# A change to a kernel

A Trainium2 kernel in Tile for eight cores. Each change is traced through the code before it is run; then its result is given, and at the end why.

## The inputs

From the reference program:

~~~python
D_MODEL = 1024
BATCH = 1
SEQ = 512
DEPTH = 1
N_HEADS = 8
HEAD_DIM = 64
ATTN_WIDTH = N_HEADS * HEAD_DIM
MOBA_BLOCK = 256
MOBA_TOPK = 3
Q_CHUNK = 128
POOL_WINDOWS = (2, 4, 8, 16)
N_POOL_GROUPS = len(POOL_WINDOWS)
POOL_WIDTH = D_MODEL // 2
POOL_GROUP_IN = POOL_WIDTH // N_POOL_GROUPS
POOL_GROUP_OUT = D_MODEL // N_POOL_GROUPS
N_BRANCHES = 2
IN_PROJ_WIDTH = 3 * ATTN_WIDTH + POOL_WIDTH + N_BRANCHES * D_MODEL
N_EXPERT_GROUPS = 4
EXPERTS_PER_GROUP = 8
N_EXPERTS = N_EXPERT_GROUPS * EXPERTS_PER_GROUP
TOP_K_INNER = 2
EXPERT_HIDDEN = 256
N_ADA = 6
EPS = 1e-6
kernel_name = "hybrid_moba_pool_hiermoe_adaln"
_drawn_inputs = setup_float32
def setup_float32(seed: int = 0) -> dict:
    key = jax.random.key(0)
    ks = jax.random.split(key, 24)
    f32 = jnp.float32
    L, D = DEPTH, D_MODEL
    def nrm(k, shape, s):
        return jax.random.normal(k, shape, f32) * s
    return {
        "x": nrm(ks[0], (BATCH, SEQ, D), 1.0),
        "c": nrm(ks[1], (BATCH, D), 1.0),
        "w_ada": nrm(ks[2], (L, D, N_ADA * D), 0.5 * D ** -0.5),
        "b_ada": nrm(ks[3], (L, N_ADA * D), 0.01),
        "norm1": 1.0 + nrm(ks[4], (L, D), 0.05),
        "w_in": nrm(ks[5], (L, D, IN_PROJ_WIDTH), D ** -0.5),
        "q_norm": 1.0 + nrm(ks[6], (L, HEAD_DIM), 0.05),
        "k_norm": 1.0 + nrm(ks[7], (L, HEAD_DIM), 0.05),
        "w_attn_up": nrm(ks[8], (L, ATTN_WIDTH, D), ATTN_WIDTH ** -0.5),
        "w_pool": nrm(ks[9], (L, N_POOL_GROUPS, POOL_GROUP_IN, POOL_GROUP_OUT), POOL_GROUP_IN ** -0.5),
        "pool_scale": 1.0 + nrm(ks[10], (L, D), 0.1),
        "w_out": nrm(ks[11], (L, D, D), D ** -0.5),
        "norm2": 1.0 + nrm(ks[12], (L, D), 0.05),
        "w_router_g": nrm(ks[13], (L, D, N_EXPERT_GROUPS), D ** -0.5),
        "b_router_g": nrm(ks[14], (L, N_EXPERT_GROUPS), 0.01),
        "w_router_e": nrm(ks[15], (L, D, N_EXPERTS), D ** -0.5),
        "b_router_e": nrm(ks[16], (L, N_EXPERTS), 0.01),
        "w1": nrm(ks[17], (L, N_EXPERT_GROUPS, EXPERTS_PER_GROUP, D, EXPERT_HIDDEN), D ** -0.5),
        "w3": nrm(ks[18], (L, N_EXPERT_GROUPS, EXPERTS_PER_GROUP, D, EXPERT_HIDDEN), D ** -0.5),
        "w2": nrm(ks[19], (L, N_EXPERT_GROUPS, EXPERTS_PER_GROUP, EXPERT_HIDDEN, D), EXPERT_HIDDEN ** -0.5),
    }
def setup_float32(seed=0):
    import zlib
    import numpy as np
    out = dict(_drawn_inputs(seed))
    spreads = {}
    factors = {'b_ada': 4.5,
     'norm1': 5.324,
     'q_norm': 8.0,
     'k_norm': 8.0,
     'pool_scale': 3.319,
     'norm2': 3.939,
     'b_router_g': 8.0,
     'b_router_e': 8.0}
    for name, (base, spread) in spreads.items():
        noise = np.random.default_rng([zlib.crc32(name.encode()), seed]).standard_normal(out[name].shape)
        drawn = base * np.exp(spread * noise) if base else spread * noise
        out[name] = __import__('jax').numpy.asarray(drawn.astype(out[name].dtype))
    for name, factor in factors.items():
        out[name] = (out[name] * factor).astype(out[name].dtype)
    return out
def setup_inputs():
    return {k: jnp.asarray(v).astype(jnp.bfloat16) for k, v in setup_float32(0).items()}
~~~

## The kernel

This version passes the check below. Parts that the changes do not touch are left out, as marked.

~~~python
import numpy as np
import ml_dtypes
from concourse import mybir
import concourse.bass as bass
F = mybir.dt.float32
BF = mybir.dt.bfloat16
FR = mybir.dt.float32r
H = mybir.dt.float16
ET = mybir.EngineType
U32 = mybir.dt.uint32
ALU = mybir.AluOpType
ACT = mybir.ActivationFunctionType
AX = mybir.AxisListType
ALL = [list(range(8))]
EIGHT = ("core_a", "core_b", "hbm")
EPS = 1e-6
NEG = -1e30
SLOTS = 64
def input_shard_spec():
    grp = ("core_a", "core_b")
    return {
        "w_ada": (None, EIGHT, None),
        "c": (None, EIGHT),
        "w_pool": (None, grp, None, "hbm"),
        "w1": (None, grp, "hbm", None, None),
        "w3": (None, grp, "hbm", None, None),
        "w2": (None, grp, "hbm", None, None),
    }
# ... lines 29 to 56 left out
def kernel(tc, ins, outs):
    nc = tc.nc
    cbn, cfn, tabn = _consts()
    cb_d = nc.inline_tensor(cbn, name="kc_cb")
    cf_d = nc.inline_tensor(cfn, name="kc_cf")
    tab_d = nc.inline_tensor(tabn, name="kc_tab")
    with tc.sbuf_pool(name="sb", bufs=1) as sb, tc.psum_pool(name="ps", bufs=8) as pp, \
            tc.sbuf_pool(name="mx", bufs=1) as mxp:
        _body(tc, ins, outs, sb, pp, mxp, cb_d, cf_d, tab_d)
def _body(tc, ins, outs, sb, pp, mxp, cb_d, cf_d, tab_d):
    nc = tc.nc
    V, S, G, T, SY = nc.vector, nc.scalar, nc.gpsimd, nc.tensor, nc.sync
    out = outs[0]
    HAND = {ET.PE, ET.Activation, ET.DVE, ET.SP, ET.Pool}
    def st(shape, dt, name, **kw):
        return sb.tile(shape, dt, name=name, **kw)
    def after(a, b):
        tc.add_manual_dep(a.ins, b.ins.name,
                          mybir.DependencyInfo(mybir.DependencyClass.Sync, mybir.DependencyReason.DATA), reason="pace")
    def bank(shape=(128, 512), dt=F, name="bank"):
        return pp.tile(list(shape), dt, name=name, tag="b")
    def bcast(dst, src, pattern, n=None):
        kw = {"repeat": pattern} if " S p" not in pattern.split("->")[0] and "S" not in pattern.split("->")[0] else {"rearrange": pattern}
        with tc.collective(replica_groups=ALL, shared_outs=[dst], sems=1) as cc:
            (recv,) = cc.sems
            inc = cc.remote_dma_broadcast_einops(dst, src, remote_sem=recv, **kw)
            cc.wait_inc(recv, inc, acquire=[dst])
    def warm(n, src, d=None):
        d = d or bank(name="warm")
        for i in range(n):
            T.matmul(d[:], src[:, 0:128], src[:, 0:512], start=True, stop=True)
    ROW = [128, 8, 64]
    kept = {}
    with tc.manual_schedule(engines=HAND):
        pools = _early(**locals())
    _dense(nc, tc, V, S, G, T, SY, st, mxp, bank, bcast, **kept)
    for p in pools:
        p.__exit__(None, None, None)
def _early(tc, ins, outs, sb, pp, mxp, cb_d, cf_d, tab_d, nc, V, S, G, T, SY, out, HAND, st, after, bank, bcast, ROW, warm, kept):
    ea = tc.sbuf_pool(name="ea", bufs=1)
    eap = ea.__enter__()
    e1 = tc.sbuf_pool(name="e1", bufs=1)
    e1p = e1.__enter__()
    def et(shape, dt, name, **kw):
        return eap.tile(shape, dt, name=name, **kw)
    S.preload_act_table_set("natural_log_exp_and_others")
    zero = e1p.tile([128, 512], BF, name="zero", offset=16384)
# ... lines 104 to 108 left out
    wada = e1p.tile([128, 2048], BF, name="wada", offset=0)
# ... lines 110 to 113 left out
    xt = e1p.tile([128, 4, 1024], BF, name="xt", offset=4096)
    for i in range(4):
        SY.dma_start(out=xt[:, i, :], in_=ins["x"][0, i * 128:(i + 1) * 128, :])
    eva = st([128, 8, 16], F, "eva")
    evb = st([128, 8, 32], F, "evb")
    ada_cc = tc.collective(replica_groups=ALL, shared_outs=[eva[:]], sems=1)
    cc = ada_cc.__enter__()
    G.dma_start(out=vecs[0:48, :], in_=ins["b_ada"][0, :].rearrange("(a b) -> a b", b=128))
    G.dma_start(out=vecs[48:56, :], in_=ins["norm1"][0, :].rearrange("(a b) -> a b", b=128))
# ... lines 123 to 134 left out
    V.memset(epsc[:], EPS)
    onesf = et([128, 128], F, "onesf")
    V.memset(onesf[:], 1.0)
    hb = e1p.tile([128, 128], F, name="hb", offset=24576)
    V.memset(hb[:], 0.0)
# ... lines 140 to 143 left out
    V.tensor_copy(onesH[:], hb[:])
    V.tensor_copy(ones1[:], onesf[:, 0:2])
    p32 = et([128, 528], F, "p32")
    sbt = et([128, 528], F, "sbt")
    V.memset(p32[:, 0:16], 0.0)
    th = st([128, 1], F, "th")
    S.activation(th[:], ccol[:], ACT.Exp, scale=-1.0)
    V.tensor_scalar(th[:], th[:], 1.0, None, op0=ALU.add)
    V.reciprocal(th[:], th[:])
    ca = st([128, 1], F, "ca")
    V.tensor_tensor(ca[:], th[:], ccol[:], op=ALU.mult)
    chl = st([128, 2], BF, "chl")
    V.tensor_copy(chl[:, 0:1], ca[:])
    V.tensor_tensor(chl[:, 1:2], ca[:], chl[:, 0:1], op=ALU.subtract)
    mod = st([128, 48], F, "mod")
    def ada_mm(wada, c0, c1, nm):
        n = c1 - c0
        ps = bank((128, n, 2), F, "adaps")
        for j in range(n):
            T.matmul(ps[:, j, :], wada[:, j * 128:(j + 1) * 128], chl[:], start=True, stop=True)
        return ps
    def ada_sum(ps, nm):
        part = st([128, ps.shape[1]], F, "part" + nm)
        return part, V.tensor_reduce(part[:], ps[:], axis=AX.X, op=ALU.add)
    def ada_recv(every, c0, c1):
        red = V.tensor_reduce(mod[:, c0:c1], every[:].rearrange("p r f -> p f r"), axis=AX.X, op=ALU.add)
        V.tensor_tensor(mod[:, c0:c1], mod[:, c0:c1], badaT[:, c0:c1], op=ALU.add)
        return red
    tpid = T.partition_id()
    wb = bank(name="warm")
    warm(8, zero, wb)
    adaa = ada_mm(wada, 0, 16, "a")
    parta, reda = ada_sum(adaa, "a")
    inc = cc.remote_dma_broadcast_einops(eva[:], parta[:], remote_sem=cc.sems[0], repeat="R p f -> S p R f")
    cc.wait_inc(cc.sems[0], inc, acquire=[eva[:]])
    ada_cc.__exit__(None, None, None)
    win = et([128, 8, 320], BF, "win")
    wi = ins["w_in"]
    def load_win(off, idx, n, o):
        return SY.dma_start(out=win[:, :, o:o + n], in_=wi[0, :, bass.ds(idx * n + off, n)].rearrange("(k p) n -> p k n", p=128))
    after(load_win(0, pid, 64, 0), reda)
    load_win(512, pid, 64, 64)
    load_win(1024, pid, 64, 128)
    load_win(1536, p2, 128, 192)
    wg = et([128, 8, 256], FR, "wg")
    gpre = et([128, 2, 512], F, "gpre")
    wgb = gpre[:].bitcast(BF)
    for q in range(2):
        SY.dma_start(out=wgb[:, q, :].rearrange("p (k n) -> p k n", k=8),
                     in_=wi[0, :, bass.ds(pid * 128 + 2048 + 1024 * q, 128)].rearrange("(k p) n -> p k n", p=128))
    tab = st([128, 24], F, "tab")
    SY.dma_start(out=tab[:], in_=tab_d[bass.ds(pid, 1), :].broadcast_to([128, 24]))
    wpl = st([128, 128], BF, "wpl")
    SY.dma_start(out=wpl[:], in_=ins["w_pool"][0, 0, :, :])
    psb = st([128, 1], BF, "psb")
    SY.dma_start(out=psb[:], in_=ins["pool_scale"][0, bass.ds(pid * 128, 128)].rearrange("(p o) -> p o", o=1))
    xo = e1p.tile([64, 1024], BF, name="xo", offset=24576)
    SY.dma_start(out=xo[:], in_=ins["x"][0, bass.ds(pid * 64, 64), :])
    wadb = e1p.tile([128, 4096], BF, name="wadb", offset=16384)
    for i in range(4):
        SY.dma_start(out=wadb[:, i * 1024:1024 + i * 1024], in_=ins["w_ada"][0, :, 2048 + i * 1024:3072 + i * 1024])
    wup = mxp.tile([128, 8, 1024], BF, name="wup", offset=0)
    upv = ins["w_attn_up"][0, :, :].rearrange("(h d) n -> d h n", d=64)
# ... lines 207 to 216 left out
    wout = mxp.tile([128, 8, 1024], BF, name="wout", offset=16384)
    wov = ins["w_out"][0, :, :].rearrange("(k p) n -> p k n", p=128)
    for i in range(8):
        for h in range(2):
            SY.dma_start(out=wout[:, i, 512 * h:512 * h + 512], in_=wov[:, i, 512 * h:512 * h + 512])
    cf = st([128, 322], F, "cf")
    SY.dma_start(out=cf[:], in_=cf_d[:, :])
    vps = [bank((128, 64), BF, "vps") for _ in range(2)]
    wb2 = bank(name="warm")
    xps = [bank((128, 2, 512), BF, "xp") for _ in range(4)]
    warm(3, wada, wb2)
    for i in range(4):
        for k in range(8):
            T.transpose(xps[k // 2][:, k % 2, i * 128:(i + 1) * 128], xt[:, i, k * 128:(k + 1) * 128], ident)
        if i == 1:
            T.transpose(vps[0][:, 0:56], vecs[:], ident[0:56, 0:56])
            warm(1, xt[:, 0, :], wb2)
        if i == 2:
            warm(2, xt[:, 0, :], wb2)
    warm(2, xt[:, 0, :], wb2)
    T.transpose(vps[1][:, 0:9], vecs2[:], ident[0:9, 0:9])
    warm(2, xt[:, 0, :], wb2)
    ssq = st([128, 4], F, "ssq")
    junk = e1p.tile([128, 1024], BF, name="junk", offset=12288)
    junk2 = e1p.tile([128, 1024], BF, name="junk2", offset=14336)
# ... lines 242 to 248 left out
    A1 = st([128, 8], F, "A1")
    V.scalar_tensor_tensor(A1[:], mod[:, 8:16], 1.0, n1T, op0=ALU.add, op1=ALU.mult)
    V.scalar_tensor_tensor(junk2[:], xt[:, 3, :], 1.0, xt[:, 3, :], op0=ALU.mult, op1=ALU.mult, accum_out=ssq[:, 3:4])
    V.tensor_copy(vt[:, 56:65], vps[1][:, 0:9])
# ... lines 253 to 256 left out
    hl = et([128, 8, 512], BF, "hl")
    B1 = st([128, 8, 2], BF, "B1")
    B1g = st([128, 8, 2], FR, "B1g")
    hr = {}
    def widen(eng, k):
        hr[k] = e1p.tile([128, 512], FR, name="hr%d" % k, offset=2048 * ORD.index(k))
        eng.tensor_tensor(hr[k][:], hh[:, k, :], hl[:, k, :], op=ALU.add)
    rc = st([128, 12], F, "rc")
    rc2 = st([128, 2, 12], BF, "rc2")
    lnr = st([128, 4], F, "lnr")
    qk = bank(name="qk")
    pz = bank(name="pz")
    zbp = None
    rcT = et([24, 128], BF, "rcT")
    rsb = et([128, 512], F, "rsb")
    rib = et([128, 512], F, "rib")
    zb = st([128, 4], F, "zb")
    def zcol(ps, o, k, parts):
        for h in parts:
            T.matmul(ps[:], win[:, k, o:o + 128], h[:, k, :], start=(k == 0 and h is hh), stop=(k == 7 and h is hl),
                     skip_group_check=True)
    def zshift(g, o, n):
        for k in range(8):
            T.matmul(zbp[0:n, g, :], win[:, k, o:o + n], B1[:, k, :], start=(k == 0), stop=(k == 7))
        V.tensor_reduce(zb[0:n, g:g + 1], zbp[0:n, g, :], axis=AX.X, op=ALU.add)
    def rows(dst, r0):
        for i in range(4):
            T.matmul(dst[:, i * 128:(i + 1) * 128], sel24[:, r0 + i:r0 + i + 1].to_broadcast([24, 128]), rcT[:], start=True, stop=True)
    vz = bank((128, 4, 64), F, "vz")
    ORD = (0, 2, 4, 6, 1, 3, 5, 7)
    def vcol(k):
        for h in (hh, hl):
            for i in range(4):
                T.matmul(vz[:, i, :], h[:, k, i * 128:(i + 1) * 128], win[:, k, 128:192], start=(k == 0 and i == 0 and h is hh),
                         stop=(k == 7 and h is hl), skip_group_check=True)
    def hi(ps, o, k):
        T.matmul(ps[:], win[:, k, o:o + 128], hh[:, k, :], start=(k == 0), stop=False, skip_group_check=True)
    def lo(ps, o, k):
        T.matmul(ps[:], win[:, k, o:o + 128], hl[:, k, :], start=False, stop=(k == 7), skip_group_check=True)
    for ki, k in enumerate(ORD):
        xk = xps[k // 2][:, k % 2, :]
        S.activation(hh[:, k, :], xk, ACT.Copy, scale=A1[:, k:k + 1])
        if ki in (2, 5):
            xf = e1p.tile([128, 512], F, name="xf%d" % ki, offset={2: 12288, 5: 14336}[ki])
            S.activation(xf[:], xk, ACT.Copy, scale=A1[:, k:k + 1])
            G.tensor_tensor(hl[:, k, :], xf[:], hh[:, k, :], op=ALU.subtract)
            if ki == 2:
                widen(G, ORD[0])
# ... lines 305 to 309 left out
        else:
            V.scalar_tensor_tensor(hl[:, k, :], xk, A1[:, k:k + 1], hh[:, k, :], op0=ALU.mult, op1=ALU.subtract)
        hi(qk, 0, k)
        if ki > 0:
# ... lines 314 to 318 left out
        if ki == 7:
            S.copy(rcT[:], rps[:])
            for q in range(2):
                S.copy(wg[:, :, q * 128:(q + 1) * 128], wgb[:, q, :].rearrange("p (k n) -> p k n", k=8))
        if ki == 3:
            S.activation(lnr[:], ssq[:], ACT.Ln, scale=1.0 / 1024, bias=epsc[:, 0:1])
            S.activation(rc[:, 0:4], lnr[:], ACT.Exp, scale=-0.5)
            S.activation(rc[:, 4:8], lnr[:], ACT.Exp, scale=0.5)
            V.tensor_copy(B1[:, :, 0:1], mod[:, 0:8].unsqueeze(2))
            V.tensor_tensor(B1[:, :, 1:2], mod[:, 0:8].unsqueeze(2), B1[:, :, 0:1], op=ALU.subtract)
            V.tensor_copy(B1g[:, :, 0:1], mod[:, 0:8].unsqueeze(2))
            V.tensor_tensor(B1g[:, :, 1:2], mod[:, 0:8].unsqueeze(2), B1g[:, :, 0:1], op=ALU.subtract)
            V.tensor_scalar(rc[:, 8:12], ssq[:], EPS / 1024, EPS * EPS, op0=ALU.mult, op1=ALU.add)
            V.tensor_copy(rc2[:, 0, :], rc[:])
            V.tensor_tensor(rc2[:, 1, :], rc[:], rc2[:, 0, :], op=ALU.subtract)
        if ki == 5:
            rps = bank((24, 128), BF, "rps")
            T.transpose(rps[:], rc2[:].rearrange("p a b -> p (a b)"), ident)
    zbp = bank((128, 4, 2), F, "zbp")
    for k in range(8):
        T.matmul(zbp[:, 0, :], win[:, k, 0:128], B1[:, k, :], start=(k == 0), stop=(k == 7))
    V.tensor_reduce(zb[:, 0:1], zbp[:, 0, :], axis=AX.X, op=ALU.add)
    rbp = bank(name="rbp")
    rows(rbp, 4)
    S.copy(rib[:], rbp[:])
    vcol(ORD[4])
    vcol(ORD[5])
# ... lines 346 to 354 left out
    C = [slice(0, 256), slice(256, 512)]
    msq = [bank((128, 256), F, "msq") for _ in range(2)]
    for a in range(2):
        V.scalar_tensor_tensor(qf[:, C[a]], rib[:, C[a]], zb[:, 0:1], qk[:, C[a]], op0=ALU.mult, op1=ALU.add)
        S.activation(qsq[:, C[a]], qf[:, C[a]], ACT.Square)
    widen(V, ORD[6])
    widen(V, ORD[7])
    def msqmm(a):
        for i in range(2):
            T.matmul(msq[a][:, i * 128:(i + 1) * 128], sel24[:, 8 + 2 * a + i:9 + 2 * a + i].to_broadcast([24, 128]), rcT[:],
                     start=(i == 0), stop=False, skip_group_check=True)
        T.matmul(msq[a][:], onesH[:], qsq[:, C[a]], start=False, stop=True, skip_group_check=True)
    def qnorm(a):
        c = C[a]
        S.activation(rq[:, c], msq[a][:], ACT.Ln)
        S.activation(rq[:, c], rq[:, c], ACT.Exp, scale=-0.5)
        V.scalar_tensor_tensor(qkn[:, c], qf[:, c], gain[:, 0:1], rq[:, c], op0=ALU.mult, op1=ALU.mult)
    def qhi(a):
        c = C[a]
        S.copy(K1[64:128, c], qkn[64:128, c])
        S.copy(Lq[0:64, c], qkn[0:64, c])
        return G.tensor_copy(K1[0:64, c], qkn[64:128, c])
    def qlo(a):
        c = C[a]
        V.tensor_tensor(K2[64:128, c], qkn[64:128, c], K1[64:128, c], op=ALU.subtract)
        V.tensor_tensor(Lq[64:128, c], qkn[0:64, c], Lq[0:64, c], op=ALU.subtract)
        V.tensor_copy(K2[0:64, c], K2[64:128, c])
    rbp2 = bank(name="rbp2")
    vcol(ORD[6])
    vcol(ORD[7])
    rows(rbp2, 0)
    S.copy(rsb[:], rbp2[:])
    msqmm(0)
    msqmm(1)
# ... lines 389 to 399 left out
    for i in range(4):
        S.activation(vx[:, i, :], vz[:, i, :], ACT.Copy, scale=rc[:, i:i + 1])
    S.preload_act_table_set("exp_and_others")
    for i in range(8):
# ... lines 404 to 406 left out
    P = et([128, 1280], F, "P")
# ... lines 408 to 411 left out
    POFF = [0, 128, 384, 768]
    pT = [et([128, 384], FR, "pT0"), et([128, 512], FR, "pT1"), et([128, 384], FR, "pT2")]
    PT = {(0, 0): (0, 0), (0, 1): (0, 128), (1, 1): (0, 256), (0, 2): (1, 0), (0, 3): (1, 128), (1, 2): (1, 256), (1, 3): (1, 384),
          (2, 2): (2, 0), (2, 3): (2, 128), (3, 3): (2, 256)}
    at = et([128, 512], BF, "at")
    sps = {}
    def score(i):
        n = 128 * (i + 1)
        ps = sps[i] = bank((128, n), F, "sp")
        T.matmul(ps[:], Lq[:, i * 128:n], K1[:, 0:n], start=True, stop=False)
        T.matmul(ps[:], Lq[:, i * 128:n], K2[:, 0:n], start=False, stop=False)
        T.matmul(ps[:, i * 128:n], ident, maskS, start=False, stop=True)
    def softmax(i):
        n = 128 * (i + 1)
        V.reduce_max(mneg[:, i:i + 1], sps[i][:], axis=AX.X, negate=True)
        S.activation(P[:, POFF[i]:POFF[i] + n], sps[i][:], ACT.Exp, bias=mneg[:, i:i + 1], accum_out=den[:, i:i + 1])
    def recip(i):
        V.reciprocal(rden[:, i:i + 1], den[:, i:i + 1])
        V.tensor_scalar(diag[:, i, :], ident, rden[:, i:i + 1], None, op0=ALU.mult)
    tps = {}
    def turn(i):
        for j in range(i + 1):
            g, c0 = PT[(j, i)]
            if g not in tps:
                tps[g] = bank((128, (384, 512, 384)[g]), F, "tp")
            T.matmul(tps[g][:, c0:c0 + 128], P[:, POFF[i] + 128 * j:POFF[i] + 128 * j + 128], diag[:, i, :], start=True, stop=True)
    avs = {}
    def weigh(a):
        av = avs[a] = bank((64, 256), F, "av")
        n = 2 * a + 2
        for j in range(n):
            lo = max(128 * j, 256 * a)
            g, c0 = PT[(j, lo // 128)]
            w = 256 * a + 256 - lo
            T.matmul(av[:, 256 - w:256], vx[:, j, :], pT[g][:, c0:c0 + w], start=(j == 0), stop=(j == n - 1))
    def attend(a):
        S.activation(at[0:64, C[a]], avs[a][:], ACT.Identity, bias=zb[0:64, 1:2])
        return V.scalar_tensor_tensor(at[64:128, C[a]], avs[a][:], zb[0:64, 1:2], at[0:64, C[a]], op0=ALU.add, op1=ALU.subtract)
    pl = et([128, 512], F, "pl")
    plh = et([128, 512], BF, "plh")
    pll = et([128, 512], BF, "pll")
    def pool_sum():
        V.tensor_tensor_scan(sbt[:, 16:528], p32[:, 16:528], p32[:, bass.ds(lag, 512)], 0.0, op0=ALU.add, op1=ALU.subtract)
    def pool_end():
        V.scalar_tensor_tensor(pl[:, 16:512], sbt[:, 32:528], tab[:, 4:5], p32[:, 32:528], op0=ALU.mult, op1=ALU.subtract)
        V.tensor_tensor(pl[:, 0:16], sbt[:, 16:32], tab[:, 8:24], op=ALU.mult)
        V.tensor_tensor(pl[:, 0:16], pl[:, 0:16], p32[:, 16:32], op=ALU.subtract)
    gsend = st([128, 2, 512], F, "gsend")
    gpz = bank(name="gpz")
    zbh = st([128, 2], F, "zbh")
    def gate_lin(q, ps):
        V.tensor_tensor(gpre[:, q, :], ps[:], rsb[:], op=ALU.mult)
    def gate_tanh(q, dst):
        S.activation(dst, gpre[:, q, :], ACT.Tanh, scale=0.5, bias=zbh[:, q:q + 1])
    gaz = bank(name="gaz")
    def gate(q, ps):
        for i, k in enumerate(ORD):
            T.matmul(ps[:], wg[:, k, q * 128:(q + 1) * 128], hr[k][:], start=(i == 0), stop=(i == 7))
    score(0)
    score(1)
    softmax(0)
    softmax(1)
    score(2)
    score(3)
    softmax(2)
    softmax(3)
    recip(0)
    recip(1)
    gate(0, gaz)
    gsh = bank((2, 256), F, "gsh")
    for k in range(8):
        T.matmul(gsh[:], B1g[:, k, :], wg[:, k, :], start=(k == 0), stop=(k == 7))
    adab = ada_mm(wadb, 16, 48, "b")
    gshs = e1p.tile([2, 256], F, name="gshs", offset=16384)
    S.copy(gshs[:], gsh[:])
    pool_sum()
    turn(0)
    turn(1)
    recip(2)
    recip(3)
    partb, _ = ada_sum(adab, "b")
    bcast(evb[:], partb[:], "R p f -> S p R f")
    arecv = st([128, 8, 64], BF, "arecv")
    grecv = [st([128, 8, 64], F, "grecv%d" % q) for q in range(2)]
    own_cc = tc.collective(replica_groups=ALL, shared_outs=[arecv[:], grecv[0][:], grecv[1][:]], sems=3)
    cc = own_cc.__enter__()
    pool_end()
    S.copy(pT[0][:], tps[0][:])
    S.copy(plh[:], pl[:])
    gate(1, gpz)
    for k in range(8):
        T.matmul(zbp[0:64, 1, :], win[:, k, 128:192], B1[:, k, :], start=(k == 0), stop=(k == 7))
    for q in range(2):
        T.matmul(zbp[:, 2 + q, 0:1], gshs[:, q * 128:(q + 1) * 128], onesf[0:2, 0:1], start=True, stop=True)
    turn(2)
    turn(3)
    gate_lin(0, gaz)
    V.tensor_tensor(pll[:], pl[:], plh[:], op=ALU.subtract)
    V.tensor_reduce(zb[0:64, 1:2], zbp[0:64, 1, :], axis=AX.X, op=ALU.add)
    V.tensor_scalar(zbh[:], zbp[:, 2:4, 0], 0.5, None, op0=ALU.mult)
    gate_tanh(0, gsend[:, 0, :])
    inc = cc.remote_dma_broadcast_einops(grecv[0][:], gsend[:, 0, :], remote_sem=cc.sems[0], rearrange="R p (S t) -> S p R t")
    gate_lin(1, gpz)
    ada_recv(evb, 16, 48)
    g1 = st([128, 8], F, "g1")
    V.tensor_scalar(g1[:], mod[:, 16:24], 0.5, None, op0=ALU.mult)
    A2 = st([128, 8], F, "A2")
    V.scalar_tensor_tensor(A2[:], mod[:, 32:40], 1.0, n2T, op0=ALU.add, op1=ALU.mult)
    B2s = st([128, 8, 2], BF, "B2s")
    V.tensor_copy(B2s[:, :, 0:1], mod[:, 24:32].unsqueeze(2))
    V.tensor_tensor(B2s[:, :, 1:2], mod[:, 24:32].unsqueeze(2), B2s[:, :, 0:1], op=ALU.subtract)
    m2 = st([128, 2, 2, 8], BF, "m2")
    V.tensor_copy(m2[:, :, 0, :], B2s[:].rearrange("p k q -> p q k"))
    V.tensor_copy(m2[:, 0, 1, :], mod[:, 40:48])
    V.tensor_tensor(m2[:, 1, 1, :], mod[:, 40:48], m2[:, 0, 1, :], op=ALU.subtract)
    weigh(0)
    S.copy(pT[1][:], tps[1][:])
    V.tensor_copy(pT[2][:], tps[2][:])
    bp = bank(name="bp")
    T.matmul(bp[:], wpl[:], plh[:], start=True, stop=False)
    T.matmul(bp[:], wpl[:], pll[:], start=False, stop=True)
    psc = st([128, 1], F, "psc")
    V.tensor_copy(psc[:], psb[:])
    gate_tanh(1, gpre[:, 1, :])
    weigh(1)
    m2p = bank((32, 128), BF, "m2p")
    T.transpose(m2p[:], m2[:].rearrange("p a b c -> p (a b c)"), ident)
    m2T = st([32, 128], BF, "m2T")
    attend(0)
    at_done = attend(1)
    V.tensor_copy(m2T[:], m2p[:])
    bpe = et([128, 512], F, "bpe")
    S.activation(bpe[:], bp[:], ACT.Copy, scale=psc[:, 0:1])
    V.scalar_tensor_tensor(gsend[:, 1, :], gpre[:, 1, :], 1.0, bpe[:], op0=ALU.add, op1=ALU.mult)
    inca = cc.remote_dma_broadcast_einops(arecv[:], at[:], remote_sem=cc.sems[1], rearrange="R p (S t) -> S p R t")
    incg = cc.remote_dma_broadcast_einops(grecv[1][:], gsend[:, 1, :], remote_sem=cc.sems[2], rearrange="R p (S t) -> S p R t")
    cc.wait_inc(cc.sems[0], inc, acquire=[grecv[0][:]])
    cc.wait_inc(cc.sems[1], inca, acquire=[arecv[:]])
    cc.wait_inc(cc.sems[2], incg, acquire=[grecv[1][:]])
    own_cc.__exit__(None, None, None)
    S.preload_act_table_set("natural_log_exp_and_others")
    xops = bank((128, 8, 64), BF, "xops")
    for k in range(8):
        T.transpose(xops[:, k, :], xo[:, k * 128:(k + 1) * 128], ident[0:64, 0:64])
    xoT = st(ROW, F, "xoT")
    S.copy(xoT[:], xops[:])
    brp = bank((128, 40), F, "brp")
    for k in range(8):
        for q in range(2):
            T.matmul(brp[:], B2s[:, k, q:q + 1].to_broadcast([128, 128]), wr[:, k, :], start=(k == 0 and q == 0), stop=False)
    T.matmul(brp[:], onesb[0:1, :], br[:], start=False, stop=True)
    brow = st([128, 40], F, "brow")
    V.tensor_copy(brow[:], brp[:])
    g2r = st([128, 2, 512], F, "g2r")
    warm(2, wout[:, 0, :])
    for hf in range(2):
        gps = bank(name="gps")
        for c in range(4):
            r = 8 + hf * 4 + c
            T.matmul(gps[:, c * 128:(c + 1) * 128], sel32[:, r:r + 1].to_broadcast([32, 128]), m2T[:], start=True, stop=True)
        S.copy(g2r[:, hf, :], gps[:])
    e1.__exit__(None, None, None)
    la = tc.sbuf_pool(name="la", bufs=1, reuse_waits="tile")
    lap = la.__enter__()
    def lt(shape, dt, name, **kw):
        return lap.tile(shape, dt, name=name, **kw)
    w13 = [(lt if e > 1 else st)([128, 2, 8, 256], BF, "w13_%d" % e) for e in range(4)]
    w2 = [(lt if e > 1 else st)([128, 2, 1024], BF, "w2_%d" % e) for e in range(4)]
    def load_expert(e, qs=(0, 1), first=None):
        for q in qs:
            nm = ("w1", "w3")[q]
            for h in range(4):
                ld = SY.dma_start(out=w13[e][:, q, 2 * h:2 * h + 2], in_=ins[nm][0, 0, e, 256 * h:256 * h + 256, :].rearrange("(k p) n -> p k n", p=128))
                if first is not None and h == 0:
                    after(ld, first)
    def load_w2(e, first=None):
        for h in range(4):
            ld = SY.dma_start(out=w2[e][:, h // 2, 512 * (h % 2):512 * (h % 2) + 512], in_=ins["w2"][0, 0, e, 128 * (h // 2):128 * (h // 2) + 128, 512 * (h % 2):512 * (h % 2) + 512])
            if first is not None and h == 0:
                after(ld, first)
    load_expert(0)
    load_w2(0)
    load_expert(1, (0,))
    load_expert(1, (1,), at_done)
    load_w2(1)
    for e in (2, 3):
        load_expert(e)
        load_w2(e)
    kept.update(_late(**locals()))
    return la, ea
def _late(mxp, nc, tc, V, S, G, T, SY, out, st, lt, after, bank, bcast, ROW, ident, onesb, ones1, cb, cf, wup, wout, wr, epsc,
          arecv, grecv, xoT, g1, A2, brow, g2r, B2s, mod, tpid, w13, w2, warm, load_expert, load_w2, **_):
    tri2 = cb[:, 384:512]
    islot = cb[:, 512:576]
    irow = cb[:, 576:608]
    tri128 = cb[:, 768:896]
    iota256 = cf[:, 0:256]
    iota32 = cf[:, 256:288]
    iota4 = cf[:, 256:260]
    rowid = cf[:, 320:322]
# ... lines 612 to 623 left out
    PAIR = [slice(2 * m, 2 * m + 2) for m in range(4)]
    for n in range(8):
        for r in range(8):
            T.matmul(bap[n // 2][:, n % 2, :], wup[:, r, n * 128:(n + 1) * 128], arecv[:, r, :], start=(r == 0), stop=(r == 7))
    def mlo(m):
        c = PAIR[m]
        G.tensor_tensor(ml[:, c], mg[:, c], mh[:, c], op=ALU.subtract)
    def gate2(eng, e, fc):
        w = w2[e][:, fc, :]
        eng.tensor_tensor(w, w, g2r[:].rearrange("p a b -> p (a b)"), op=ALU.mult)
    def gated(m):
        c = PAIR[m]
        V.scalar_tensor_tensor(mg[:, c], grecv[0][:, c], 1.0, bap[m][:], op0=ALU.add, op1=ALU.mult)
    def summed(m):
        c = PAIR[m]
        V.tensor_tensor(mg[:, c], mg[:, c], grecv[1][:, c], op=ALU.add)
        S.copy(mh[:, c], mg[:, c])
    gated(0)
    gated(1)
# ... lines 643 to 656 left out
    def proj(n, k):
        for w in (mh, ml):
            T.matmul(mo[n % 4][:, n // 4, :], wout[:, k, n * 128:(n + 1) * 128], w[:, k, :],
                     start=(n < 4 and k == 0 and w is mh), stop=(k == 7 and w is ml), skip_group_check=True)
    for m in range(2):
# ... lines 662 to 664 left out
    hc = [mxp.tile([128, 2, 256], BF, name="hc%d" % q, offset=1024 * q) for q in range(4)]
    hs = [mxp.tile([128, 2, 256], BF, name="hs%d" % q, offset=4096 + 1024 * q) for q in range(4)]
    ht = [st([128, 256], BF, "ht%d" % c) for c in range(2)]
    cw = st([128, 2, 32], H, "cw")
    ind = st([128, 2, 32], BF, "ind")
    tok_cc = tc.collective(replica_groups=ALL, shared_outs=[t[:] for t in hc + [cw, ind]], sems=6)
    cc = tok_cc.__enter__()
    htp = [bank((128, 256), BF, "htp") for _ in range(2)]
    lp = bank((128, 40), F, "lp")
    ms2 = bank((128, 2), F, "ms2")
    def turned(m):
        for dh in range(2):
            T.transpose(htp[m // 2][dh * 64:dh * 64 + 64, m % 2 * 128:m % 2 * 128 + 128], h2h[:, 4 * dh + m, :], ident)
    def token_rows(c):
        S.activation(ht[c][:], htp[c][:], ACT.Copy, scale=rs2[:, 0:1])
    def logits(m):
        for k in (m, m + 4):
            T.matmul(ms2[:], sq2[:, k].rearrange("p a b -> p (a b)"), onesb[:, 0:2], start=(k == 0), stop=(k == 7))
        for k in (m, m + 4):
            for hf in (0, 64):
                for w in (h2h, h2l):
                    T.matmul(lp[hf:hf + 64, :], w[:, k, :], wr[:, k, :], start=(k == 0 and w is h2h), stop=(k == 7 and w is h2l),
                             skip_group_check=True)
    for m in range(4):
# ... lines 689 to 692 left out
        for n in (m, m + 4):
            V.scalar_tensor_tensor(x2[:, n, :], mo[m][:, n // 4, :], g1[:, n:n + 1], xoT[:, n, :], op0=ALU.mult, op1=ALU.add)
        V.tensor_tensor(xa[:, c], x2[:, c], A2[:, c].unsqueeze(2).to_broadcast([128, 2, 64]), op=ALU.mult)
        S.copy(h2h[:, c], xa[:, c])
        xb = x2[:, c].unsqueeze(2).to_broadcast([128, 2, 2, 64])
        if m == 3:
# ... lines 699 to 701 left out
        if m == 3:
            warm(2, xwarm)
            turned(0)
            turned(1)
        G.tensor_tensor(h2l[:, c], xa[:, c], h2h[:, c], op=ALU.subtract)
    logits(0)
    logits(1)
# ... lines 709 to 711 left out
    logits(3)
    warm(6, xwarm)
    rs2 = st([128, 1], F, "rs2")
    S.activation(rs2[:], ms2[:, 0:1], ACT.Ln, scale=1.0 / 1024, bias=epsc[:, 0:1])
    S.activation(rs2[:], rs2[:], ACT.Exp, scale=-0.5)
    token_rows(0)
    token_rows(1)
# ... lines 719 to 722 left out
    V.tensor_copy(iotau[:], iota4)
    V.scalar_tensor_tensor(lg[:], lp[:], rs2[:, 0:1], brow[:], op0=ALU.mult, op1=ALU.add)
    gl = lg[:, 0:8]
    g8 = st([128, 8], F, "g8")
    V.max(out=g8[:], in_=gl)
    gi = st([128, 8], U32, "gi")
    V.max_index(out=gi[:], in_max=g8[:], in_values=gl)
# ... lines 730 to 733 left out
    V.scalar_tensor_tensor(el[:], pen[:].unsqueeze(2).to_broadcast([128, 4, 8]), NEG,
                           lg[:, 8:40].rearrange("p (a b) -> p a b", a=4), op0=ALU.mult, op1=ALU.add)
    V.tensor_scalar(gneg[:], g8[:, 0:1], -1.0, None, op0=ALU.mult)
    gex = st([128, 4], F, "gex")
# ... lines 738 to 741 left out
    V.max(out=e8[:], in_=elf)
    best = st([128, 8], F, "best")
    V.tensor_reduce(best[:], el[:].rearrange("p a (c e) -> p (a c) e", e=4), axis=AX.X, op=ALU.max)
    pick = st([128, 32], BF, "pick")
    tco = st([128, 8], BF, "tco")
# ... lines 747 to 749 left out
    T.matmul(rko[:], tri2[0:64, :], tco[0:64], start=True, stop=True)
    warm(1, xwarm)
    ex = st([128, 1], F, "ex")
    S.activation(ex[:], e8[:, 0:1], ACT.Exp, scale=-1.0, bias=e8[:, 1:2])
    S.preload_act_table_set("exp_and_others")
    ot = st([128, 2, 8, 16], BF, "ot")
    ei = st([128, 8], U32, "ei")
    V.max_index(out=ei[:], in_max=e8[:], in_values=elf)
# ... lines 758 to 765 left out
    cm2 = st([128, 32], F, "cm2")
    V.scalar_tensor_tensor(w12[:, 0:1], ex[:], 1.0, gsum[:], op0=ALU.add, op1=ALU.mult)
    V.reciprocal(w12[:, 0:1], w12[:, 0:1])
    V.tensor_scalar(cm2[:], iota32, eif[:, 1:2], None, op0=ALU.is_equal)
    hp = [bank((128, 2, 256), F, "hp") for _ in range(4)]
    def otm(a, rows):
        return ot[rows, a].rearrange("p r q -> p (r q)")
    def pack(c):
        for a in range(2):
            for dh in range(2):
                rows = slice(dh * 64, dh * 64 + 64)
                T.matmul(hp[2 * c + dh][:, a, :], otm(a, rows), ht[c][rows, :], start=(a == 0), stop=True, skip_group_check=True)
    def of_rows(src, dst):
        wp = bank((128, 2, 32), F, "wcp")
        for a in range(2):
            T.matmul(wp[:, a, :], otm(a, slice(0, 64)), src[0:64, :], start=(a == 0), stop=True, skip_group_check=True)
        return lambda: V.tensor_copy(dst[:], wp[:])
# ... lines 783 to 786 left out
    pack(1)
    warm(4, xwarm)
    fold()
    def row_send(q):
        (V.tensor_copy if q == 2 else S.copy)(hs[q][:], hp[q][:])
        return cc.remote_dma_broadcast_einops(hc[q][:].rearrange("p a f -> p (a f)"), hs[q][:].rearrange("p a f -> p (a f)"),
                                              remote_sem=cc.sems[q], rearrange="R (S p) f -> S (R p) f")
    def small(dst, src, sem):
        return cc.remote_dma_broadcast_einops(dst[:].rearrange("p a f -> p (a f)"), src[:].rearrange("p a f -> p (a f)"),
                                              remote_sem=cc.sems[sem], rearrange="R (S p) f -> S (R p) f")
    inci = small(ind, ic, 5)
    inch = [row_send(q) for q in range(4)]
    cc.wait_inc(cc.sems[5], inci, acquire=[ind[:]])
    for q in range(4):
        cc.wait_inc(cc.sems[q], inch[q], acquire=[hc[q][:]])
    gate2(G, 2, 1)
    posp = bank((128, 2, 4), F, "posp")
    mine = bass.ds(tpid * 4, 4)
    T.matmul(posp[:], tri128, ind[:, :, mine], start=True, stop=False)
    T.matmul(posp[:, 1, :], onesb[:], ind[:, 0, mine], start=False, stop=True)
    warm(2, xwarm)
    oh = mxp.tile([128, 2, 4, 64], BF, name="oh", offset=28672)
    xg = mxp.tile([128, 8, 256], BF, name="xg", offset=24576)
# ... lines 810 to 813 left out
    V.tensor_tensor(w12[:, 1:2], w12[:, 0:1], ex[:], op=ALU.mult)
    V.scalar_tensor_tensor(cmh[:], cm2[:], w12[:, 1:2], cm[:], op0=ALU.mult, op1=ALU.add)
    b2 = mod[:, 24:32]
    KS = [4 * (q % 2) + 2 * (q // 2) + i for q in range(4) for i in range(2)]
    for n, k in enumerate(KS):
# ... lines 819 to 822 left out
        if n % 2:
            V.tensor_scalar(xg[:, k, :], gb[:], b2[:, k:k + 1], None, op0=ALU.add)
        else:
            S.activation(xg[:, k, :], gb[:], ACT.Identity, bias=b2[:, k:k + 1])
        if n == 3:
            fold = of_rows(cmh, wc)
        if n == 5:
            fold()
            incc = small(cw, wc, 4)
            cc.wait_inc(cc.sems[4], incc, acquire=[cw[:]])
            tok_cc.__exit__(None, None, None)
            for e, fc in ((3, 0), (3, 1)):
# ... lines 835 to 839 left out
    counts = st([128, 12], F, "counts")
    V.scalar_tensor_tensor(counts[:, 0:4], ind[:, 1, bass.ds(vpid * 4, 4)], 256.0, posp[:, 1, :], op0=ALU.mult, op1=ALU.add)
    V.scalar_tensor_tensor(counts[:, 4:12], tco[:], 64.0, rko[:], op0=ALU.mult, op1=ALU.add)
    V.tensor_scalar(counts[:, 4:12], counts[:, 4:12], 2.0, None, op0=ALU.mult)
    most = st([128, 1], F, "most")
    V.reduce_max(most[:], counts[:], axis=AX.X)
    hid = lt([128, 4, 2, 64], BF, "hid")
    y = lt([128, 2, 2, 512], BF, "y")
    def down(pr):
        for hf in range(2):
# ... lines 850 to 855 left out
            if pr and hf:
                for c in range(2):
                    S.copy(y[:, pr, hf, c * 256:c * 256 + 256], yp[:, c * 256:c * 256 + 256])
            else:
                (S.copy if hf else V.tensor_copy)(y[:, pr, hf, :], yp[:])
    def up(e):
        ab = bank((128, 2, 2, 64), F, "ab")
        for k in KS:
            for m in range(2):
                for fc in range(2):
                    T.matmul(ab[:, m, fc, :], w13[e][:, m, k, fc * 128:(fc + 1) * 128], xg[:, k, e * 64:e * 64 + 64],
                             start=(k == KS[0] and m == 0 and fc == 0), stop=(k == KS[7]), skip_group_check=True)
        tt = st([128, 2, 64], F, "tt%d" % e)
        S.activation(tt[:], ab[:, 0], ACT.Tanh, scale=0.5)
        V.scalar_tensor_tensor(tt[:], tt[:], 1.0, ab[:, 0], op0=ALU.add, op1=ALU.mult)
        V.tensor_tensor(hid[:, e], tt[:], ab[:, 1], op=ALU.mult)
    up(0)
# ... lines 873 to 876 left out
    et = st([128, 2, 64], BF, "et")
    S.copy(et[:], etp[:])
    slp = bank((128, 2, 5), F, "slp")
    for pr in range(2):
# ... lines 881 to 890 left out
    for pr in range(2):
        V.tensor_scalar(sm[:, pr, :], iota256, sl[:, pr, 0:1], sl[:, pr, 1:2], op0=ALU.is_equal, op1=ALU.mult)
    S.copy(x2h[:], x2[:])
    G.tensor_tensor(x2l[:], x2[:], x2h[:], op=ALU.subtract)
    up(2)
    up(3)
    down(0)
    down(1)
    part = [mxp.tile([128, 2, 2, 128], BF, name="part%d" % c, offset=16384 + 1024 * c) for c in range(4)]
    precv = [mxp.tile([128, 2, 2, 128], BF, name="precv%d" % c, offset=8192 + 1024 * c) for c in range(4)]
    og = [mxp.tile([128, 8, 256], BF, name="og%d" % c, offset=24576 + 4096 * c) for c in range(2)]
    o = [st([128, 128], BF, "o%d" % c) for c in range(4)]
    mosts = st([128, 8, 1], F, "mosts")
    ov = out[0, :, :].rearrange("(r t) (h f) -> h t r f", r=8, h=2)
    with tc.collective(replica_groups=ALL, shared_outs=[t[:] for t in precv + og + [mosts]], sems=9) as cc:
        sems = cc.sems
        incm = cc.remote_dma_broadcast_einops(mosts[:], most[:], remote_sem=sems[8], repeat="R p f -> S p R f")
        ops = []
        for c in range(4):
# ... lines 910 to 912 left out
        def rows_out(c, pr):
            for a in range(2):
                T.matmul(ops[c][a][:, a], sm[:, pr, a * 128:(a + 1) * 128], y[:, pr, :, c * 128:(c + 1) * 128],
                         start=(pr == 0 and (a == 0 or c in (0, 3))), stop=(pr == 1), skip_group_check=True)
        rows_out(0, 0)
        rows_out(1, 0)
        for c in range(4):
            rows_out(c, 1)
            if c in (0, 3):
                S.copy(part[c][:, 0], ops[c][0][:, 0])
                V.tensor_copy(part[c][:, 1], ops[c][1][:, 1])
            else:
                (V.tensor_copy if c == 1 else S.copy)(part[c][:], ops[c][0][:])
            if c < 2:
                rows_out(c + 2, 0)
            inc = cc.remote_dma_broadcast_einops(precv[c][:].rearrange("p a h f -> p (a h f)"), part[c][:].rearrange("p a h f -> p (a h f)"),
                                                 remote_sem=sems[c], rearrange="R (S p) f -> S (R p) f")
        for c in range(4):
            for w in (x2h, x2l):
                for dh in range(2):
                    T.matmul(fin[c][dh * 64:dh * 64 + 64, :], w[:, dh * 4 + c, :], ident, start=(w is x2h), stop=False, skip_group_check=True)
        for c in range(4):
            cc.wait_inc(sems[c], inc, acquire=[precv[c][:]])
            for a in range(2):
                for dh in range(2):
                    T.matmul(fin[c][dh * 64:dh * 64 + 64, :], et[:, a, :], precv[c][:, a, dh, :], start=False, stop=(a == 1), skip_group_check=True)
            (S.copy if c % 2 else V.tensor_copy)(o[c][:], fin[c][:])
            inc2 = cc.remote_dma_broadcast_einops(og[c // 2][:, :, c % 2 * 128:c % 2 * 128 + 128], o[c][:], remote_sem=sems[4 + c], repeat="R p f -> S p R f")
        cc.wait_inc(sems[8], incm, acquire=[mosts[:]])
        for c in range(4):
            cc.wait_inc(sems[4 + c], inc2, acquire=[og[c // 2][:]])
    mostf = st([128, 1], F, "mostf")
    V.reduce_max(mostf[:], mosts[:].rearrange("p r o -> p (r o)"), axis=AX.X)
    mosti = st([128, 1], mybir.dt.int32, "mosti")
    V.tensor_copy(mosti[:], mostf[:])
    for c in range(2):
        SY.dma_start(out=ov[0][:, :, c * 256:(c + 1) * 256], in_=og[c][0:64])
        S.dma_start(out=ov[1][:, :, c * 256:(c + 1) * 256], in_=og[c][64:128])
    return {k: v for k, v in locals().items() if k in ("ht", "ident", "cmh", "x2h", "x2l", "ov", "mosti", "mod", "w13", "w2", "xa", "mg", "mh")}
def _dense(nc, tc, V, S, G, T, SY, st, mxp, bank, bcast, ident, ht, cmh, x2h, x2l, ov, mosti, mod, w13, w2, xa, mg, mh):
    most = nc.values_load(mosti[127:128, 0:1], min_val=0, max_val=512)
    with tc.If(most > SLOTS):
        hg = [mxp.tile([128, 8, 256], BF, name="hg%d" % c, offset=4096 * c) for c in range(2)]
        for c in range(2):
            bcast(hg[c][:], ht[c][:], "R p f -> S p R f")
        cgh = st([128, 8, 4], H, "cgh")
        cg = st([128, 8, 4], F, "cg")
        bcast(cgh[:], cmh[:], "R p (S e) -> S p R e")
        V.tensor_copy(cg[:], cgh[:])
        hT = mxp.tile([128, 8, 512], BF, name="hT", offset=8192)
# ... lines 963 to 969 left out
        hid = mxp.tile([128, 4, 2, 512], BF, name="dhid", offset=24576)
# ... lines 971 to 980 left out
        part = mxp.tile([128, 8, 512], BF, name="dpart", offset=16384)
# ... lines 982 to 996 left out
        precv = mxp.tile([128, 8, 512], BF, name="dprecv", offset=8192)
# ... lines 998 to 1008 left out
        og = mxp.tile([128, 8, 512], BF, name="dog", offset=24576)
# ... lines 1010 to 1013 left out
~~~

## The check

Each version is built for the chip and then run in the instruction-level simulator with its race detector on. The run must end, and the outputs must be finite and agree with the reference within bounds. A version can fail by a data race, a semaphore race, a deadlock, NaN or inf, wrong values, a read of memory that it has not written, or a refusal by the build. The simulator fills memory that was never written with NaN and refuses most reads of bytes that still belong to an earlier tile. Tile gives a tile its slot at its first write; tiles of one tag take their slots in the order in which the code first writes them, while other ready work may be reordered; a deadlock over slots is found when the kernel is built. The race detector takes semaphore waits and drains, with what follows from them, as order. Queue order serves between TensorE's matmuls and transposes, except in the row-tile case below; on another engine it does not order a compute instruction's write after an earlier compute instruction's read, whatever the distance. It also counts as data races, when nothing orders them, two engines on one PSUM bank and 32-partition quadrant, reads included; two matmuls from different row tiles of one tiling mode into one bank and quadrant; and two Pool instructions in which different Q7 cores both read or both write the same 16 partitions, the cores being counted from each operand's start partition. A wait on an engine's compute instruction covers its earlier compute instructions. Most reads of SBUF or PSUM bytes last written under another tensor's name are refused, padding included.

## Change 1, to the kernel above

~~~diff
--- before.py
+++ after.py
@@ -475,43 +475,61 @@
     score(3)
     softmax(2)
     softmax(3)
+    gate(0, gaz)
     recip(0)
     recip(1)
-    gate(0, gaz)
-    gsh = bank((2, 256), F, "gsh")
-    for k in range(8):
-        T.matmul(gsh[:], B1g[:, k, :], wg[:, k, :], start=(k == 0), stop=(k == 7))
-    adab = ada_mm(wadb, 16, 48, "b")
-    gshs = e1p.tile([2, 256], F, name="gshs", offset=16384)
-    S.copy(gshs[:], gsh[:])
-    pool_sum()
     turn(0)
     turn(1)
     recip(2)
     recip(3)
+    S.copy(pT[0][:], tps[0][:])
+    turn(2)
+    turn(3)
+    for k in range(8):
+        T.matmul(zbp[0:64, 1, :], win[:, k, 128:192], B1[:, k, :], start=(k == 0), stop=(k == 7))
+    pool_sum()
+    gsh = bank((2, 256), F, "gsh")
+    for k in range(8):
+        T.matmul(gsh[:], B1g[:, k, :], wg[:, k, :], start=(k == 0), stop=(k == 7))
+    S.copy(pT[1][:], tps[1][:])
+    V.tensor_copy(pT[2][:], tps[2][:])
+    V.tensor_reduce(zb[0:64, 1:2], zbp[0:64, 1, :], axis=AX.X, op=ALU.add)
+    weigh(0)
+    weigh(1)
+    gshs = e1p.tile([2, 256], F, name="gshs", offset=16384)
+    S.copy(gshs[:], gsh[:])
+    pool_end()
+    for q in range(2):
+        T.matmul(zbp[:, 2 + q, 0:1], gshs[:, q * 128:(q + 1) * 128], onesf[0:2, 0:1], start=True, stop=True)
+    adab = ada_mm(wadb, 16, 48, "b")
+    gate(1, gpz)
+    attend(0)
+    at_done = attend(1)
     partb, _ = ada_sum(adab, "b")
-    bcast(evb[:], partb[:], "R p f -> S p R f")
     arecv = st([128, 8, 64], BF, "arecv")
     grecv = [st([128, 8, 64], F, "grecv%d" % q) for q in range(2)]
-    own_cc = tc.collective(replica_groups=ALL, shared_outs=[arecv[:], grecv[0][:], grecv[1][:]], sems=3)
+    own_cc = tc.collective(replica_groups=ALL, shared_outs=[arecv[:], grecv[0][:], grecv[1][:], evb[:]], sems=4)
     cc = own_cc.__enter__()
-    pool_end()
-    S.copy(pT[0][:], tps[0][:])
+    inca = cc.remote_dma_broadcast_einops(arecv[:], at[:], remote_sem=cc.sems[1], rearrange="R p (S t) -> S p R t")
+    ince = cc.remote_dma_broadcast_einops(evb[:], partb[:], remote_sem=cc.sems[3], repeat="R p f -> S p R f")
+    cc.wait_inc(cc.sems[3], ince, acquire=[evb[:]])
     S.copy(plh[:], pl[:])
-    gate(1, gpz)
-    for k in range(8):
-        T.matmul(zbp[0:64, 1, :], win[:, k, 128:192], B1[:, k, :], start=(k == 0), stop=(k == 7))
-    for q in range(2):
-        T.matmul(zbp[:, 2 + q, 0:1], gshs[:, q * 128:(q + 1) * 128], onesf[0:2, 0:1], start=True, stop=True)
-    turn(2)
-    turn(3)
     gate_lin(0, gaz)
-    V.tensor_tensor(pll[:], pl[:], plh[:], op=ALU.subtract)
-    V.tensor_reduce(zb[0:64, 1:2], zbp[0:64, 1, :], axis=AX.X, op=ALU.add)
     V.tensor_scalar(zbh[:], zbp[:, 2:4, 0], 0.5, None, op0=ALU.mult)
     gate_tanh(0, gsend[:, 0, :])
     inc = cc.remote_dma_broadcast_einops(grecv[0][:], gsend[:, 0, :], remote_sem=cc.sems[0], rearrange="R p (S t) -> S p R t")
+    V.tensor_tensor(pll[:], pl[:], plh[:], op=ALU.subtract)
+    bp = bank(name="bp")
+    T.matmul(bp[:], wpl[:], plh[:], start=True, stop=False)
+    T.matmul(bp[:], wpl[:], pll[:], start=False, stop=True)
+    psc = st([128, 1], F, "psc")
+    V.tensor_copy(psc[:], psb[:])
     gate_lin(1, gpz)
+    bpe = et([128, 512], F, "bpe")
+    gate_tanh(1, gpre[:, 1, :])
+    S.activation(bpe[:], bp[:], ACT.Copy, scale=psc[:, 0:1])
+    V.scalar_tensor_tensor(gsend[:, 1, :], gpre[:, 1, :], 1.0, bpe[:], op0=ALU.add, op1=ALU.mult)
+    incg = cc.remote_dma_broadcast_einops(grecv[1][:], gsend[:, 1, :], remote_sem=cc.sems[2], rearrange="R p (S t) -> S p R t")
     ada_recv(evb, 16, 48)
     g1 = st([128, 8], F, "g1")
     V.tensor_scalar(g1[:], mod[:, 16:24], 0.5, None, op0=ALU.mult)
@@ -524,27 +542,10 @@
     V.tensor_copy(m2[:, :, 0, :], B2s[:].rearrange("p k q -> p q k"))
     V.tensor_copy(m2[:, 0, 1, :], mod[:, 40:48])
     V.tensor_tensor(m2[:, 1, 1, :], mod[:, 40:48], m2[:, 0, 1, :], op=ALU.subtract)
-    weigh(0)
-    S.copy(pT[1][:], tps[1][:])
-    V.tensor_copy(pT[2][:], tps[2][:])
-    bp = bank(name="bp")
-    T.matmul(bp[:], wpl[:], plh[:], start=True, stop=False)
-    T.matmul(bp[:], wpl[:], pll[:], start=False, stop=True)
-    psc = st([128, 1], F, "psc")
-    V.tensor_copy(psc[:], psb[:])
-    gate_tanh(1, gpre[:, 1, :])
-    weigh(1)
     m2p = bank((32, 128), BF, "m2p")
     T.transpose(m2p[:], m2[:].rearrange("p a b c -> p (a b c)"), ident)
     m2T = st([32, 128], BF, "m2T")
-    attend(0)
-    at_done = attend(1)
     V.tensor_copy(m2T[:], m2p[:])
-    bpe = et([128, 512], F, "bpe")
-    S.activation(bpe[:], bp[:], ACT.Copy, scale=psc[:, 0:1])
-    V.scalar_tensor_tensor(gsend[:, 1, :], gpre[:, 1, :], 1.0, bpe[:], op0=ALU.add, op1=ALU.mult)
-    inca = cc.remote_dma_broadcast_einops(arecv[:], at[:], remote_sem=cc.sems[1], rearrange="R p (S t) -> S p R t")
-    incg = cc.remote_dma_broadcast_einops(grecv[1][:], gsend[:, 1, :], remote_sem=cc.sems[2], rearrange="R p (S t) -> S p R t")
     cc.wait_inc(cc.sems[0], inc, acquire=[grecv[0][:]])
     cc.wait_inc(cc.sems[1], inca, acquire=[arecv[:]])
     cc.wait_inc(cc.sems[2], incg, acquire=[grecv[1][:]])
@@ -563,7 +564,6 @@
     brow = st([128, 40], F, "brow")
     V.tensor_copy(brow[:], brp[:])
     g2r = st([128, 2, 512], F, "g2r")
-    warm(2, wout[:, 0, :])
     for hf in range(2):
         gps = bank(name="gps")
         for c in range(4):
~~~

### Trace

1. The hunks, in order.
 - Schedule block: `gate(0, gaz)` moves ahead of `recip(0)`. `gsh`, `gshs`, `pool_sum`, the `zbp` group, `weigh`, `attend` and `pool_end` move. `ada_mm(wadb, 16, 48, "b")` moves to after the `gshs` matmuls. All banks use tag "b".
 - Collective: the separate `bcast(evb[:], ...)` goes. `evb` joins `own_cc`, with `sems=4` and index 3 for it.
 - The `bp`, `psc` and `bpe` work and its send move ahead of `ada_recv`.
 - The old places of `weigh`, `attend`, the copies and the sends are deleted.
 - `warm(2, wout[:, 0, :])` is deleted.

2. PSUM slots. There are 8, and each is taken at first write. `zbp` is held throughout; `sp` 0 to 3 give 5 and `gaz` 6. `turn(0)` and `turn(1)` take tp0 (7). `softmax` frees the four `sp` banks without any later PE work. `turn(2)` opens groups 1 and 2, so the live banks are `zbp`, `gaz`, tp1 and tp2, with tp0 freed by its copy. Then come `gsh` and the two `av` banks: 7. tp1 and tp2 free at the copies before `weigh`. Next, `adaps` and `gpz` with `zbp`, `gaz`, av0, av1 and possibly `gsh` make 7. `bp` fits as an eighth at most, and `m2p` follows after `attend` has freed the `av` banks. No bank count exceeds 8.

3. Attention order. `weigh(0)` reads pT[0] columns 0:256 for j=0 and 256:384 for j=1. For `weigh(1)`, j=0 reads pT[1] 0:256, j=1 reads pT[1] 256:512, j=2 reads pT[2] 0:256 and j=3 reads pT[2] 256:384. All three copies precede it. `attend` reads `zb[0:64, 1:2]`, written by the `V.tensor_reduce` placed before `weigh(0)`. `inca` follows both `attend` calls. These readers have their writers ahead of them.

4. `zbp` columns. Group 1 finishes and is read by `V.tensor_reduce`; then the `2 + q` matmuls write column 0 of groups 2 and 3, which `zbh` reads. Each is a single complete group, so a cleared written-bit harms no open sum. Tile serializes same-bank access by two engines within a tensor.

5. Who owns the bytes of `gshs`? `wadb` is `[128, 4096]` BF at `offset=16384` in `e1p`: 8192 bytes per partition, 16384 to 24576. `gshs` is `[2, 256]` F at `offset=16384`: 1024 bytes, 16384 to 17408. They overlap. In the earlier order, `adab = ada_mm(wadb, 16, 48, "b")` stood before `S.copy(gshs[:], gsh[:])`, so the last read of `wadb` preceded the first write of `gshs`. In the new order the code reads:
 - `S.copy(gshs[:], gsh[:])`
 - `T.matmul(zbp[:, 2 + q, 0:1], gshs[:, ...], ...)`
 - `adab = ada_mm(wadb, 16, 48, "b")`

 `ada_mm` reads `wadb[:, j * 128:(j + 1) * 128]`; j=0 covers bytes 16384 to 16640, j=3 ends at 17408, and j=31 ends at 24576. So j=0 to 3 need bytes that `gshs` claims.

6. Which failure follows? `gshs` gets its place at its first write, the `S.copy`. That place is free only once `wadb` is released, and a release depends on all accessors of the tile, including the 32 matmuls of `ada_mm`. Those stand on the PE behind the two `zbp[:, 2 + q, 0:1]` matmuls, which read `gshs`. The block runs under `tc.manual_schedule(engines=HAND)` and HAND holds `ET.PE` and `ET.Activation`, so neither queue is rearranged. The cycle: `S.copy(gshs)` waits for the release of `wadb`; the release waits for `ada_mm`; `ada_mm` is queued behind the `2 + q` matmuls; those wait for `S.copy(gshs)`. Nothing breaks it.

7. Could the write go ahead without the release? Then `ada_mm` would read partitions 0 and 1 of `wadb` last written under `gshs`, a refused read. The release rule comes first, since the slot is settled when the kernel is built.

8. The collective. `evb` is in `shared_outs` and semaphore 3 is used only by `ince`; 0, 1 and 2 keep `inc`, `inca` and `incg`. `ada_recv` follows the wait with its `acquire`. The removed `bcast` wait is replaced by `cc.wait_inc(cc.sems[3], ...)`. No index is shared.

9. The tail. `plh` is copied after `pool_end`, and `pll` before the `bp` matmuls. `gate_tanh(1, ...)` follows `gate_lin(1, gpz)`. `at_done` still exists for `load_expert`. The deleted `warm` writes only a scratch bank.

10. Weighing: the one fault is the overlap of `gshs` with the still needed `wadb`, present on every schedule. Forecast: a slot cycle found at the build. A refused read is the lesser possibility, should placement not wait for the release.

Verdict before the run: it deadlocks (chance of passing: 4 in 100).

### Result

The version deadlocked.

~~~text
concourse.bass_interp.DeadlockException: Deadlock detected!
Tile gshs_668 (needed by I-669, InstTensorCopy from kernel.py::500) is waiting for a slot of tag 'offset=16384 bytes=1024 bufs=1 align_bytes=32' of pool 'e1' (bufs=1); live tiles on the bytes of that tag's free slots: wadb_215.
If tiles on the same bytes must be live at the same time, give one of them other bytes, for example with offset= or a larger ring window.
Core 0, ins I-673, InstMatmult from kernel.py::503 deadlocked waiting for instruction I-669, InstTensorCopy from kernel.py::500 to complete in instruction I-673
Core 0, ins I-674, InstMatmult from kernel.py::503 deadlocked waiting for instruction I-669, InstTensorCopy from kernel.py::500 to complete in instruction I-674
Core 0, ins I-674, InstMatmult from kernel.py::503 deadlocked waiting for instruction I-673, InstMatmult from kernel.py::503 to start in instruction I-674
Core 0, ins I-676, InstMatmult from kernel.py::163 deadlocked waiting for instruction I-674, InstMatmult from kernel.py::503 to start in instruction I-676
Core 0, ins I-677, InstMatmult from kernel.py::163 deadlocked waiting for instruction I-676, InstMatmult from kernel.py::163 to start in instruction I-677
Core 0, ins I-678, InstMatmult from kernel.py::163 deadlocked waiting for instruction I-676, InstMatmult from kernel.py::163 to start in instruction I-678
Core 0, ins I-679, InstMatmult from kernel.py::163 deadlocked waiting for instruction I-677, InstMatmult from concourse/kernel
~~~

## Trying a fix

Steps 5 and 6 found it: `gshs_668`, first written by I-669, waits for `wadb_215`; I-673 and I-674 are the `zbp` matmuls, I-676 onward `ada_mm` matmuls. The message is cut in its last line. The last read of `wadb` must precede the `gshs` copy.

~~~diff
--- before.py
+++ after.py
@@ -497,4 +497,5 @@
     weigh(0)
     weigh(1)
+    adab = ada_mm(wadb, 16, 48, "b")
     gshs = e1p.tile([2, 256], F, name="gshs", offset=16384)
     S.copy(gshs[:], gsh[:])
@@ -502,5 +503,4 @@
     for q in range(2):
         T.matmul(zbp[:, 2 + q, 0:1], gshs[:, q * 128:(q + 1) * 128], onesf[0:2, 0:1], start=True, stop=True)
-    adab = ada_mm(wadb, 16, 48, "b")
     gate(1, gpz)
     attend(0)
~~~

The 32 reads of `wadb` now stand on the PE ahead of the matmuls that read `gshs`, so `wadb` can be released and the cycle is gone. `adaps` opens beside at most `zbp`, `gaz`, `gsh` and the two `av` banks, six in all, and `gpz` makes seven. The remaining risk is a fault that the early stop hid, in the merged collective or in left-out lines; the printed order shows none. Chance of passing: 89 in 100.

The patched version passed the check.

The run confirms that the build no longer stops and that the check passes; the patched version was not run on a chip. The patch cures the fault for the check and keeps the rest of the change. The `gshs` copy waits for the 32 `ada_mm` matmuls, as it did in the kernel before the change. That the last read of `wadb` must precede the `gshs` copy holds while the two tiles share bytes: bytes of its own for `gshs`, as the message advises, are another place to mend.

## Why change 1 failed

The rule that decides the case comes from the Tile slot rules and the message: a tile gets its bytes at its first write, and only after the earlier tiles on those bytes are released. Before the change, `ada_mm(wadb, 16, 48, "b")` stood ahead of `S.copy(gshs[:], gsh[:])`, so no reader of `wadb` was queued behind a reader of `gshs`.

On a chip. The build stops while the instructions are being ordered, so no program exists and nothing reaches a chip.

The trace in hindsight. Steps 5 and 6 decided it and hold: the byte ranges, and then the PE order that puts `ada_mm` behind the matmuls reading `gshs`.

Step 6 took it that `tc.manual_schedule(engines=HAND)` keeps the written order on PE, and the message bears this out. Step 7's doubt, whether the write could go ahead without the release, is settled: the slot wait comes first and the build stops there.

The trace named no second fault, and the patched version showed none. The buffers in steps 3, 4, 8 and 9 were reached by that run, which keeps those lines. The bank order of step 2 was tested there with `adaps` opened earlier, before the `gshs` copy.

To carry over. When a hand-scheduled change moves the first write of a tile with a fixed `offset=`, or the last use of an earlier tile on its bytes, compare the byte ranges, and check that no use of the earlier tile is queued behind the new tile's first write or behind anything that waits for that write.
